# A change to a kernel

A Trainium2 kernel in raw Bass. Each change is traced through the code before it is run; then its result is given, and at the end why.

## The inputs

From the reference program:

~~~python
D_MODEL = 1024
BATCH = 1
SEQ = 1024
DEPTH = 2
DEC_BATCH = 1
DEC_SEQ = 64
PAST_LEN = 2048
CHUNK = 64
N_EVEN = (DEPTH + 1) // 2
N_ODD = DEPTH // 2
HEAD_DIM = 64
Q_BLOCK = 128
LN_EPS = 1e-5
ALPHA = (2 * DEPTH) ** 0.25
BETA = (8 * DEPTH) ** -0.25
D_FF = 4 * D_MODEL
A_HEADS = 8
A_KV_HEADS = 2
A_GROUP = A_HEADS // A_KV_HEADS
WINDOW = 128
WIN_CHUNKS = WINDOW // CHUNK
B_HEADS = 8
B_WIDTH = B_HEADS * HEAD_DIM
W_LORA = 64
A_LORA = 64
G_LORA = 128
B_COLS = 3 * B_WIDTH + W_LORA + A_LORA + G_LORA
RWKV_GN_EPS = 64e-5
C_HEADS = 4
C_VDIM = 2 * HEAD_DIM
C_WIDTH = C_HEADS * C_VDIM
D_HEADS = 8
D_KV_HEADS = 2
D_GROUP = D_HEADS // D_KV_HEADS
IDX_HEADS = 8
IDX_DIM = 64
TOPK_MAX = 256
EVEN_SPLIT = [A_HEADS * HEAD_DIM, A_KV_HEADS * HEAD_DIM, A_KV_HEADS * HEAD_DIM, B_COLS]
COLS_E = sum(EVEN_SPLIT)
COLS_O = sum(ODD_SPLIT)
D_MIX_E = A_HEADS * HEAD_DIM + B_WIDTH
D_MIX_O = C_WIDTH + D_HEADS * HEAD_DIM
kernel_name = 'chunk_streaming_hybrid_encoder_step'
~~~

The reference program's inputs, by name, type and shape:

~~~text
x_prompt: float32 [1, 1024, 1024]
x_sample: float32 [1, 64, 1024]
cache_a_k: float32 [1, 1, 128, 2, 64]
cache_a_v: float32 [1, 1, 128, 2, 64]
state_b_shift: float32 [1, 1, 1, 1792]
state_b_wkv: float32 [1, 1, 8, 64, 64]
cache_c_k: float32 [1, 1, 2048, 4, 2, 64]
cache_c_v: float32 [1, 1, 2048, 4, 128]
cache_d_k: float32 [1, 1, 2048, 2, 64]
cache_d_v: float32 [1, 1, 2048, 2, 64]
cache_d_kidx: float32 [1, 1, 2048, 64]
w_in_even: float32 [1, 1024, 2560]
sink_a: float32 [1, 8]
mu_b: float32 [1, 1792]
w0_b: float32 [1, 512]
w_up_b: float32 [1, 64, 512]
a0_b: float32 [1, 512]
a_up_b: float32 [1, 64, 512]
g_up_b: float32 [1, 128, 512]
k_k_b: float32 [1, 512]
k_a_b: float32 [1, 512]
r_k_b: float32 [1, 8, 64]
lnx_g_b: float32 [1, 512]
lnx_b_b: float32 [1, 512]
w_out_even: float32 [1, 1024, 1024]
w_in_odd: float32 [1, 1024, 2888]
lam_q1_c: float32 [1, 64]
lam_k1_c: float32 [1, 64]
lam_q2_c: float32 [1, 64]
lam_k2_c: float32 [1, 64]
subln_g_c: float32 [1, 128]
w_out_odd: float32 [1, 1024, 1024]
ln_mix_g: float32 [2, 1024]
ln_mix_b: float32 [2, 1024]
ln_ffn_g: float32 [2, 1024]
ln_ffn_b: float32 [2, 1024]
w_ff_up: float32 [2, 1024, 4096]
w_ff_down: float32 [2, 4096, 1024]
~~~

## The kernel

This version passes the check below. Parts that the changes do not touch are left out, as marked.

~~~python
import math
import numpy as np
# ... lines 3 to 12 stand in the diff
ACT = mybir.ActivationFunctionType
AX = mybir.AxisListType
D = 1024
KD = D // 128
TP = 1024
TS = 64
T = TP + TS
TB = T // 4
# ... lines 21 to 27 left out
FF = 4096
ALPHA = 4 ** 0.25
# ... lines 30 to 37 left out
ROWS = {}
# ... lines 39 to 41 left out
    ROWS[_n] = _at
# ... lines 43 to 53 left out
def constants():
# ... lines 55 to 69 left out
    for n in (1, 2, 4, 8, 16, 32):
        low = (p // (2 * n) == q // (2 * n)) & (p // n > q // n)
# ... lines 72 to 86 left out
class Steps:
    def __init__(self, nc, name, steps):
        self.sem, self.steps, self.at = nc.alloc_semaphore(name), list(steps), 0
    def step(self, name):
        assert self.steps[self.at % len(self.steps)] == name, (name, self.steps[self.at % len(self.steps)])
        self.at += 1
        return self.sem, 1
    def done(self, t, name):
        return t * len(self.steps) + self.steps.index(name) + 1
    def rounds(self, t):
        return t * len(self.steps)
def ds(start, n):
    return bass.ds(start, n) if not isinstance(start, int) else slice(start, start + n)
def repeat(engine, parts, body):
    for start, end in parts:
        if end - start == 1:
            body(start, start == 0)
        else:
            with engine.Fori(start, end) as i:
                body(i, False)
class Core:
    pass
def blocks4(ap):
    return ap.rearrange("p (b t) -> p b t", b=4)
def bank(m, b):
    return m.ps[:, b * 512:(b + 1) * 512]
def linear_out(m, buf):
# ... lines 114 to 168 stand in the diff
    return [(slot[:, 0:4], src[:, 0:4]), (slot[:, 4:8], src[:, 4:8])]
def grouped_columns(slot, w, base, a):
    return [(slot[:, :, 64 * g:64 * g + 64], w[:, :, base + 256 * g + 64 * a:base + 256 * g + 64 * a + 64])
# ... lines 172 to 212 stand in the diff
def project_out(m, name, w, mixed, grouped):
# ... lines 214 to 255 stand in the diff
                for b in range(4):
                    at = 2048 + b * 512
                    last = nc.tensor.matmul(m.ps[:, at:at + TB], m.c("mean"), sq[:, k % 2, b * TB:(b + 1) * TB],
                                            start=(k == 0), stop=(k == 7), skip_group_check=True)
                last.then_inc(*P.step(f"v{k}"))
        @block.vector
# ... lines 262 to 269 stand in the diff
            for k in range(8):
                nc.vector.tensor_tensor(m.x[:, k, :], m.x[:, k, :], rstd, ALU.mult).then_inc(*V.step(f"n{k}"))
        @block.scalar
        def _(act):
            for k in range(8):
# ... lines 275 to 277 left out
                nc.scalar.activation(sq[:, k % 2], m.x[:, k, :], ACT.Square).then_inc(*A.step(f"s{k}"))
            act.wait_ge(P.sem, P.done(0, "v7"))
            nc.scalar.activation(blocks4(rstd), linear_out(m, 1), ACT.Sqrt,
                                 bias=m.eps(0)).then_inc(*A.step("std"))
            for k in range(8):
                act.wait_ge(V.sem, V.done(0, f"n{k}"))
                nc.scalar.activation(m.x[:, k, :], m.x[:, k, :], ACT.Identity, scale=m.col(gain + k),
                                     bias=m.col(shift + k)).then_inc(*A.step(f"g{k}"))
def start(m):
    nc, io = m.nc, m.io
# ... lines 288 to 292 left out
    sample = nc.alloc_semaphore("sample_loaded")
# ... lines 294 to 300 left out
    with nc.Block() as block:
        @block.sync
        def _(sp):
            sp.dma_start(m.const, io["consts"][:, 0:m.nconst]).then_inc(consts, 16)
            sp.dma_start(natural[:, 0:8, :], io["x_prompt"][0].rearrange("(t p) d -> p t d", p=128))\
              .then_inc(prompt, 16)
            sp.dma_start(natural[0:TS, 8, :], io["x_sample"][0]).then_inc(sample, 16)
        @block.scalar
        def _(act):
            act.wait_ge(cleared, 1)
            n = 0
            for name, src, count in by_rows:
                act.dma_start(rows[ROWS[name]:ROWS[name] + count, :],
                              src[0].rearrange("(k p) -> k p", p=128)).then_inc(params, 16)
# ... lines 315 to 319 left out
            for name, src in (("mixg", "ln_mix_g"), ("mixb", "ln_mix_b"), ("ffng", "ln_ffn_g"), ("ffnb", "ln_ffn_b")):
                act.dma_start(rows[ROWS[name]:ROWS[name] + 16, :],
                              io[src].rearrange("l (k p) -> (l k) p", p=128)).then_inc(params, 16)
# ... lines 323 to 357 left out
def window_attention(m):
    nc, io = m.nc, m.io
# ... lines 360 to 371 left out
    top, low, total, sink_e, inv = (st[:, 8 * n:8 * n + 8] for n in range(5))
# ... lines 373 to 377 left out
    with nc.Block() as block:
# ... lines 379 to 390 left out
            sp.dma_start(rows(io["a_k_p"]), out_rows[:, 0, :]).then_inc(stored, 16)
            sp.dma_start(rows(io["a_k_s"])[64:128], out_rows[0:64, 1, :]).then_inc(stored, 16)
            sp.wait_ge(stored, 16 * 6)
# ... lines 394 to 399 stand in the diff
                nc.tensor.transpose(bank(m, bk)[0:n, 0:128], src, m.c("ident")).then_inc(*pre.step(name))
            for t in range(9):
                n = 128 if t < 8 else TS
# ... lines 403 to 410 left out
        def _(dve):
            for t in range(9):
                n = 128 if t < 8 else TS
                dve.wait_ge(pre.sem, pre.done(0, f"v{t}"))
                nc.vector.tensor_copy(vn[0:n, t, :], bank(m, t % 4)[0:n, 0:128]).then_inc(*prev.step(f"v{t}"))
            for name, bk, dst in (("kc", 4, kct), ("k7", 5, out_rows[:, 0, :]), ("k8", 6, out_rows[0:64, 1, :])):
                dve.wait_ge(pre.sem, pre.done(0, name))
                n = dst.shape[0]
                nc.vector.tensor_copy(dst, bank(m, bk)[0:n, 0:128]).then_inc(*prev.step(name))
    P = Steps(nc, "a_pe", ["scores", "pt0", "pt1", "out", "turn"])
    V = Steps(nc, "a_dve", [f"logits{h}" for h in range(8)] + ["max", "top", "low", "pt1", "sum", "inv", "norm"])
# ... lines 422 to 424 left out
    with nc.Block() as block:
        def rounds(engine, body):
# ... lines 427 to 431 left out
        def _(act):
            def body(t, first, sample):
# ... lines 434 to 437 left out
                nc.scalar.activation(qz[0:64, 0:4, 0:n], qs[0:64], ACT.Copy, scale=SCALE).then_inc(*A.step("q0"))
# ... lines 439 to 441 left out
                act.wait_ge(V.sem, V.done(t, "low"))
# ... lines 443 to 449 left out
                if first:
                    nc.scalar.activation(pt[:, 0:4, 1, :], move[:, :, 1, :], ACT.Copy).then_inc(*A.step("pt0"))
# ... lines 452 to 455 left out
                else:
                    nc.scalar.activation(pt[:, 0:4], move, ACT.Copy).then_inc(*A.step("pt0"))
# ... lines 458 to 464 left out
        def _(dve):
            def body(t, first, sample):
                a, _, z = keys(first, sample)
                dve.wait_ge(P.sem, P.done(t, "scores"))
                for h in range(8):
                    at = h * 256
                    nc.vector.scalar_tensor_tensor(
                        out=logits[:, h, a * 128:z], in0=m.c("distA")[:, a * 128:z],
                        scalar=-2.0 ** (-(h + 1)), in1=m.ps[:, at + a * 128:at + z],
                        op0=ALU.mult, op1=ALU.add).then_inc(*V.step(f"logits{h}"))
# ... lines 475 to 480 left out
                nc.vector.tensor_scalar(low, inv, -1.0, None, ALU.mult).then_inc(*V.step("low"))
# ... lines 482 to 503 left out
        def _(pe):
# ... lines 505 to 512 left out
            def body(t, first, sample):
# ... lines 514 to 552 left out
def rwkv_prepare(m):
    nc, io = m.nc, m.io
# ... lines 555 to 567 left out
    sg, cum, before, tmp = (m.arena[:, w + n * T:w + n * T + T] for n in range(4))
# ... lines 569 to 572 left out
    loaded = nc.alloc_semaphore("b_weights_loaded")
# ... lines 574 to 578 left out
        def _(sp):
            sp.dma_start(wa_up[0:64], io["w_up_b"][0]).then_inc(loaded, 16)
            sp.dma_start(wa_up[64:128], io["a_up_b"][0]).then_inc(loaded, 16)
            sp.dma_start(m.g_up, io["g_up_b"][0]).then_inc(loaded, 16)
            sp.wait_ge(S.sem, S.done(0, "last"))
            for n, out in enumerate(("b_shift_p", "b_shift_s")):
                sp.dma_start(io[out][0, 0, 0].rearrange("(k p) -> k p", p=128), lastr[14 * n:14 * n + 14, :])                  .then_inc(stored, 16)
            sp.wait_ge(stored, 32)
# ... lines 587 to 593 left out
                last = nc.vector.tensor_tensor(edge[:, a:b, 1], m.cols[:, ROWS["shift"] + a:ROWS["shift"] + b],
                                               p[:, at:at + b - a, TP], ALU.subtract)
# ... lines 596 to 607 left out
            nc.vector.tensor_copy(lastr[0:28, :], bank(m, 0)[0:28, 0:128]).then_inc(*S.step("last"))
        @block.tensor
        def _(pe):
            pe.wait_ge(S.sem, S.done(0, "edge"))
            nc.tensor.transpose(bank(m, 0)[0:28, 0:128], lastc, m.c("ident")).then_inc(S2, 1)
# ... lines 613 to 616 left out
    V = Steps(nc, "b_dve", ["kk", "kk2", "cum", "before", "ak", "k", "rk", "rkk", "rnorm", "kkn", "bon", "b",
                            "A", "K", "B", "pc"])
# ... lines 619 to 668 left out
            dve.wait_ge(S.sem, S.done(0, "last"))
# ... lines 670 to 706 left out
def rwkv_chunks(m):
    nc, io = m.nc, m.io
    w = m.chunk_at
    slot = {}
    for name in ("R", "A", "B", "K", "V", "Vn", "Bn", "Kn", "X0", "XT0", "XT1", "LT", "LkT", "MbT", "MkT", "T1"):
        slot[name] = m.arena[:, w:w + 512]
# ... lines 713 to 718 left out
    src = {"R": p[:, 4:8, :], "A": m.kk, "B": m.a, "K": p[:, 8:12, :], "V": p[:, 12:16, :]}
    LEVELS = (2, 4, 8, 16, 32)
    pairs = (("L", "A", "B"), ("LT", "B", "A"), ("LkT", "K", "A"), ("MbT", "B", "R"), ("MkT", "K", "R"))
# ... lines 722 to 725 left out
    V = Steps(nc, "w_dve", ["copyR", "copyA", "L", "X1", "LT", "XT1m", "XT1", "LkT", "MbT", "MkT"]
              + sum([[f"T{n}"] + ([f"X{n}"] if n < 32 else []) + [f"XT{n}"] for n in LEVELS], [])
              + ["U", "SA", "Sadd", "S"])
# ... lines 729 to 738 left out
        def _(pool):
            for n in ("R", "A", "B", "K", "V", "S"):
                last = nc.gpsimd.memset(slot[n], 0.0)
            last.then_inc(cleared, 1)
# ... lines 743 to 846 left out
    with nc.Block() as block:
# ... lines 848 to 862 left out
        def _(act):
            def between(engine):
                act.wait_ge(st_turn, 2)
                act.wait_ge(stored, 32 * 4)
            over_chunks(act, chunk_scalar, between)
# ... lines 868 to 890 left out
        def _(sp):
            sp.wait_ge(V.sem, V.rounds(NCHUNK))
            sp.wait_ge(P.sem, P.rounds(NCHUNK))
# ... lines 894 to 904 left out
def rwkv_finish(m):
# ... lines 906 to 909 left out
    V = Steps(nc, "e_dve", ["mean", "centred", "rstd", "normal", "bonus", "gated"])
    A = Steps(nc, "e_act", ["square", "std", "affine"])
    y = m.y
    with nc.Block() as block:
# ... lines 914 to 919 left out
        def _(pe):
            for h in range(4):
                if h:
                    pe.wait_ge(V.sem, V.done(h - 1, "gated"))
                sums(0, m.c("heads"), y[:, h], "mean")
                sums(2048, m.g_up[:, h * 128:h * 128 + 128], m.p[:, 19, :], "gate")
                pe.wait_ge(A.sem, A.done(h, "square"))
                sums(0, m.c("heads"), sq, "var")
        @block.vector
        def _(dve):
            for h in range(4):
# ... lines 931 to 936 left out
                nc.vector.tensor_tensor(y[:, h], y[:, h], tmp, ALU.subtract).then_inc(*V.step("centred"))
# ... lines 938 to 942 left out
                nc.vector.tensor_tensor(y[:, h], y[:, h], m.p[:, m.bonus[h], :], ALU.add).then_inc(*V.step("bonus"))
# ... lines 944 to 948 left out
        def _(act):
            for h in range(4):
                act.wait_ge(V.sem, V.done(h, "centred"))
                nc.scalar.activation(sq, y[:, h], ACT.Square).then_inc(*A.step("square"))
                act.wait_ge(P.sem, P.done(h, "var"))
                nc.scalar.activation(blocks4(tmp), linear_out(m, 0), ACT.Sqrt, bias=m.eps(2), scale=1.0 / HD)\
                    .then_inc(*A.step("std"))
                act.wait_ge(V.sem, V.done(h, "normal"))
                nc.scalar.activation(y[:, h], y[:, h], ACT.Identity, scale=m.col(ROWS["lnxg"] + h),
                                     bias=m.col(ROWS["lnxb"] + h)).then_inc(*A.step("affine"))
def turn_rows(m):
    nc, io = m.nc, m.io
# ... lines 961 to 963 left out
    m.vd = m.arena[:, w:w + 9 * 128].rearrange("p (t c) -> p t c", t=9)
    w += 9 * 128
    m.wn = m.arena[:, w:w + 72].rearrange("p (t h) -> p t h", t=9)
    w += 72
    m.odd_work = w
    rows = m.arena[:, w:w + 2 * 704].rearrange("p (s c) -> p s c", s=2)
# ... lines 970 to 972 left out
    V = Steps(nc, "r_dve", ["v", "rest"])
    stored = [nc.alloc_semaphore(f"r_stored{s}") for s in range(2)]
    lam_p = nc.alloc_semaphore("lambda_products")
    lam_e = nc.alloc_semaphore("lambda_exps")
# ... lines 977 to 982 stand in the diff
                n, c = n_of(t), slice(t * 128, t * 128 + n_of(t))
                if t >= 2:
# ... lines 985 to 1000 left out
        def _(act):
            act.wait_ge(lam_p, 2)
# ... lines 1003 to 1008 stand in the diff
                    .then_inc(*A.step("k"))
        @block.vector
        def _(dve):
# ... lines 1012 to 1014 left out
            nc.vector.tensor_reduce(m.lam[:, 0:2], m.lam_in[:, 0:4:2, :], AX.X, ALU.add).then_inc(lam_p, 1)
            dve.wait_ge(lam_e, 1)
            nc.vector.tensor_tensor(m.lam[:, 2:3], m.lam[:, 0:1], m.lam[:, 1:2], ALU.subtract).then_inc(lam_p, 1)
            dve.wait_ge(lam_p, 3)
            nc.vector.tensor_scalar(m.lam[:, 3:4], m.lam[:, 2:3], LAM_INIT, -1.0, ALU.add, ALU.mult)\
                .then_inc(lam_p, 1)
            for t in range(9):
                n, b = n_of(t), 3 * (t % 2)
# ... lines 1023 to 1028 stand in the diff
                nc.vector.tensor_copy(rows[0:n, t % 2, 512:640], r[0:n, 0:128])
                nc.vector.tensor_copy(m.vd[0:n, t, :], r[0:n, 128:256])
                nc.vector.tensor_copy(rows[0:n, t % 2, 640:704], r[0:n, 256:320])
# ... lines 1032 to 1034 left out
        def _(sp):
            for t in range(9):
                n = n_of(t)
                def out(name):
                    o = io[name + ("_p" if t < 8 else "_s")][0, 0]
                    if len(o.shape) == 4:
                        o = o.rearrange("s h m d -> s (h m d)")
                    elif len(o.shape) == 3:
# ... lines 1043 to 1046 left out
                for name, src in (("c_k", rows[0:n, t % 2, 0:512]), ("c_v", m.vn[0:n, t, :]),
                                  ("d_k", rows[0:n, t % 2, 512:640]), ("d_v", m.vd[0:n, t, :]),
                                  ("d_kidx", rows[0:n, t % 2, 640:704])):
                    sp.dma_start(out(name), src).then_inc(stored[t % 2], 16)
            sp.wait_ge(stored[0], 16 * 5 * 5)
            sp.wait_ge(stored[1], 16 * 5 * 4)
def odd_attention(m):
    nc, io = m.nc, m.io
    w = m.odd_work
    def room(n):
        nonlocal w
        w += n
        assert w <= m.limit, w
        return m.arena[:, w - n:w]
# ... lines 1061 to 1084 left out
    relu = probs[:, 0:2048].rearrange("p (s k) -> p s k", s=4)
    low, inv, best, lam_rows = small[:, 0:2], small[:, 8:16], small[:, 16:24], small[:, 24:25]
    total = small[:, 32:48].rearrange("p (s c) -> p s c", s=2)
    top = small[:, 48:50]
    PT_BANK, TURN_BANK, OUT_BANK = 5, 4, 7
    mix = room(128)
    idle = m.om[:, 5:6]
    class Family:
        def __init__(self, name, units):
            self.units, self.rounds = units, 0
            self.V = {h: Steps(nc, f"{name}_dve{h}", ["max", "low"]) for h in units}
            self.N = Steps(nc, f"{name}_norm", ["inv", "lam", "part", "norm"])
            self.Q = {h: Steps(nc, f"{name}_q{h}", ["q"]) for h in units}
            self.E = {h: Steps(nc, f"{name}_exp{h}", ["exp"]) for h in units}
            self.P = {h: Steps(nc, f"{name}_scores{h}", ["scores"]) for h in units}
            self.O = {h: Steps(nc, f"{name}_out{h}", ["out"]) for h in units}
# ... lines 1101 to 1103 left out
    loaded, fresh = nc.alloc_semaphore("cache_loaded"), nc.alloc_semaphore("cache_fresh")
    index_q, index_made, index_relu, index_read = (
        nc.alloc_semaphore(f"index_{n}") for n in ("queries", "made", "relu", "read"))
    summed, joined = nc.alloc_semaphore("index_summed"), nc.alloc_semaphore("index_joined")
    corner, selected = nc.alloc_semaphore("index_corner"), nc.alloc_semaphore("index_selected")
    rows_made, rows_turned = nc.alloc_semaphore("outputs_turned"), nc.alloc_semaphore("outputs_moved")
    ready = nc.alloc_semaphore("o_ready")
# ... lines 1111 to 1114 left out
        def _(pool):
            for a in (q.rearrange("p h q -> p (h q)"), q_s, qi.rearrange("p h q -> p (h q)"),
                      qi_s.rearrange("p b q -> p (b q)"), on_d):
                nc.gpsimd.memset(a, 0.0)
        @block.sync
        def _(sp):
            c = io["consts"]
            sp.dma_start(probs[:, 0:TP], c[:, CONST["distP"][0]:CONST["distP"][0] + TP]).then_inc(dist_loaded, 16)
            sp.dma_start(both, c[:, CONST["both"][0]:CONST["both"][0] + 128]).then_inc(dist_loaded, 16)
            sp.dma_start(on[:, 0, 0:128], c[:, CONST["corner"][0]:CONST["corner"][0] + 128]).then_inc(dist_loaded, 16)
            sp.wait_ge(free, 1)
            sp.dma_start(probs, c[:, CONST["distS"][0]:CONST["distS"][0] + LS]).then_inc(dist_loaded, 16)
# ... lines 1127 to 1152 left out
    def queries(qt, kind):
# ... lines 1154 to 1156 left out
        tiles = -(-t.nk // 128)
# ... lines 1158 to 1161 left out
        t.load = t.sample and kind == "C"
        t.ahead = 4 if t.load else 0
        t.per = len(t.f.units) * len(t.groups) + t.ahead
# ... lines 1165 to 1175 left out
        t.pieces = [(s, b, n) for s in range(heads) for b, n in t.blocks]
# ... lines 1177 to 1181 left out
    def scores(pe, t, i, h):
# ... lines 1183 to 1190 left out
        first = 0 if t.sample else TP - 128 - t.qt * 128
# ... lines 1192 to 1223 left out
        at, width = (0, 128) if t.sample else (h * 128, 128) if t.kind == "C" else (h * 64, 64)
# ... lines 1225 to 1241 left out
        if after and h in after[0].f.units and not after[0].load:
# ... lines 1243 to 1250 left out
        if after and h in after[0].f.units and after[0].load:
# ... lines 1252 to 1255 left out
    def load_queries(act, t, i, h):
# ... lines 1257 to 1260 left out
        src = flat(p[:, ds(i + t.qtile, 1), t.cols])
# ... lines 1262 to 1279 left out
        act.wait_ge(t.f.V[h].sem, t.f.V[h].done(r, "low"))
# ... lines 1281 to 1284 left out
    def move_group(act, t, i, h, local, a, z):
        act.wait_ge(turned, i * t.per + (t.turned + local + 1))
        full = min(z, t.nk // 128)
        src = bank(m, bank_of(t, local, i)).rearrange("p (t q) -> p t q", t=4)
# ... lines 1289 to 1301 left out
    def normalise(dve, t, i):
        r = i + t.round
        N, last = t.f.N, t.f.units[-1]
# ... lines 1305 to 1319 left out
        o, dst = bank(m, OUT_BANK), on[:, t.number % 2, :]
        def scaled(out, src, by):
# ... lines 1322 to 1336 left out
    def turn_outputs(pe, t):
# ... lines 1338 to 1340 left out
        src = on_d if t.sample and t.kind == "D" else on[:, t.number % 2, :]
# ... lines 1342 to 1350 left out
    def move_outputs(act, t):
        act.wait_ge(rows_made, t.number + 1)
        src = heads4(bank(m, TURN_BANK))[:, :, 0:t.n]
# ... lines 1354 to 1479 left out
    with nc.Block() as block:
        @block.tensor
        def _(pe):
            for before, run in runs:
# ... lines 1484 to 1491 left out
                def body(t, i, after):
                    for h in t.f.units:
                        unit_tensor(pe, t, i, h, after)
# ... lines 1495 to 1497 left out
        def _(act):
            for before, run in runs:
# ... lines 1500 to 1510 left out
                def body(t, i, after):
# ... lines 1512 to 1528 left out
        def _(dve):
            for before, run in runs:
# ... lines 1531 to 1537 left out
                def body(t, i, after):
                    for h in t.f.units[1:]:
                        maximum(dve, t, i, h)
                    if after:
                        maximum(dve, *after, 0)
                    normalise(dve, t, i)
                    if t.topk:
                        select(dve, t.topk, t.done, i)
# ... lines 1546 to 1548 left out
        def _(sp):
# ... lines 1550 to 1555 left out
            for h in range(2):
                sp.dma_start(cache_rows[:, :, 64 * h:64 * h + 64], ki).then_inc(loaded, 16)
            sp.wait_ge(index_made, sample_index.base + len(sample_index.pieces))
            sp.dma_start(cache_rows, ck[:, :, 0:128]).then_inc(loaded, 16)
            sp.dma_start(v_s[:, 0:NPT, :], cv[:, :, 0:128]).then_inc(loaded, 16)
            with sp.Fori(1, 4) as i:
                sp.wait_ge(g.P[0].sem, i)
                sp.dma_start(cache_rows, ck[:, :, ds(i * 128, 128)]).then_inc(loaded, 16)
                sp.wait_ge(g.O[0].sem, i)
                sp.dma_start(v_s[:, 0:NPT, :], cv[:, :, ds(i * 128, 128)]).then_inc(loaded, 16)
            sp.wait_ge(g.P[0].sem, 4)
            sp.dma_start(cache_rows, io["cache_d_k"][0, 0].rearrange("(t p) g d -> p t (g d)", p=128))\
              .then_inc(loaded, 16)
            sp.wait_ge(g.O[0].sem, 4)
            sp.dma_start(v_s[:, 0:NPT, :], io["cache_d_v"][0, 0].rearrange("(t p) g d -> p t (g d)", p=128))\
              .then_inc(loaded, 16)
def diff_finish(m):
# ... lines 1573 to 1575 left out
    gain = m.arena[:, w + 2 * T:w + 2 * T + 129]
    ones = gain[:, 1:129]
    P, V, A = Steps(nc, "f_pe", ["sum"]), Steps(nc, "f_dve", ["rstd", "normal"]), Steps(nc, "f_act", ["sq", "std"])
    ready = nc.alloc_semaphore("f_ready")
    with nc.Block() as block:
        @block.tensor
        def _(pe):
            pe.wait_ge(ready, 1)
            for h in range(4):
                pe.wait_ge(A.sem, A.done(h, "sq"))
                for b in range(4):
                    last = nc.tensor.matmul(m.ps[:, b * 512:b * 512 + TB], ones, sq[:, b * TB:(b + 1) * TB],
                                            start=True, stop=True)
                last.then_inc(*P.step("sum"))
        @block.scalar
        def _(act):
            for h in range(4):
                nc.scalar.activation(sq, m.p[:, h, :], ACT.Square).then_inc(*A.step("sq"))
                act.wait_ge(P.sem, P.done(h, "sum"))
                if h:
                    act.wait_ge(V.sem, V.done(h - 1, "normal"))
                nc.scalar.activation(blocks4(rstd), linear_out(m, 0), ACT.Sqrt, bias=m.eps(0)).then_inc(*A.step("std"))
        @block.vector
        def _(dve):
            nc.vector.memset(ones, 1.0 / 128)
            nc.vector.tensor_scalar(gain[:, 0:1], m.col(ROWS["subln"]), 1.0 - LAM_INIT, None, ALU.mult)\
                .then_inc(ready, 1)
            dve.wait_ge(ready, 1)
# ... lines 1604 to 1609 left out
def store(m):
    nc, io = m.nc, m.io
# ... lines 1612 to 1614 left out
    with nc.Block() as block:
        @block.tensor
        def _(pe):
            for t in range(9):
                n = 128 if t < 8 else TS
                if t >= 2:
                    pe.wait_ge(moved, t - 1)
                for k in range(8):
                    at = (t % 2) * 1024 + k * 128
                    last = nc.tensor.transpose(m.ps[0:n, at:at + 128], m.x[:, k, t * 128:t * 128 + n], m.c("ident"))
                last.then_inc(turned, 1)
        @block.vector
        def _(dve):
            for t in range(9):
                n = 128 if t < 8 else TS
                dve.wait_ge(turned, t + 1)
                if t >= 2:
                    dve.wait_ge(stored[t % 2], 16 * (t // 2))
                nc.vector.tensor_copy(rows[0:n, t % 2, :], m.ps[0:n, (t % 2) * 1024:(t % 2) * 1024 + 1024])\
                    .then_inc(moved, 1)
        @block.sync
        def _(sp):
            for t in range(9):
                sp.wait_ge(moved, t + 1)
                out = io["y_prompt"][0, t * 128:t * 128 + 128] if t < 8 else io["y_sample"][0]
                sp.dma_start(out, rows[0:128 if t < 8 else TS, t % 2, :]).then_inc(stored[t % 2], 16)
            sp.wait_ge(stored[0], 16 * 5)
            sp.wait_ge(stored[1], 16 * 4)
def build(nc, io, until=99):
# ... lines 1644 to 1650 stand in the diff
        at[0] += n
        return m.arena[:, at[0] - n:at[0]]
    m.nconst = CONST["distP"][0]
    m.const = room(m.nconst)
    m.cols = room(128)
    m.sink = room(8)
    m.lam_in = room(256).rearrange("p (v d) -> p v d", v=4)
    m.lam = room(8)
    m.om = room(8)
# ... lines 1660 to 1665 stand in the diff
    m.work = after_x
# ... lines 1667 to 1673 stand in the diff
    m.work += 512
    rwkv_prepare(m)
# ... lines 1676 to 1699 stand in the diff
        "g_up_b", "k_k_b", "k_a_b", "r_k_b", "lnx_g_b", "lnx_b_b", "w_out_even", "w_in_odd", "lam_q1_c", "lam_k1_c",
        "lam_q2_c", "lam_k2_c", "subln_g_c", "w_out_odd", "ln_mix_g", "ln_mix_b", "ln_ffn_g", "ln_ffn_b",
        "w_ff_up", "w_ff_down"]
_OUTS = [("y_prompt", (1, TP, D)), ("y_sample", (1, TS, D)),
# ... lines 1704 to 1713 left out
    arrays, io = {}, {}
# ... lines 1715 to 1717 left out
        io[name] = nc.dram_tensor(f"in_{name}", a.shape, F32, kind="ExternalInput").ap()
    arrays["in_consts"] = constants()
    io["consts"] = nc.dram_tensor("in_consts", (128, NCONST), F32, kind="ExternalInput").ap()
    for name, shape in _OUTS:
        io[name] = nc.dram_tensor(f"out_{name}", shape, F32, kind="ExternalOutput").ap()
# ... lines 1723 to 1725 left out
~~~

## The check

Each version is built for the chip and then run in the instruction-level simulator with its race detector on. The run must end, and the outputs must be finite and agree with the reference within bounds. A version can fail by a data race, a semaphore race, a deadlock, NaN or inf, wrong values, a read of memory that it has not written, or a refusal by the build. The simulator fills memory that was never written with NaN and refuses most reads of bytes that still belong to an earlier tile.

## Change 1, to the kernel above

~~~diff
--- before.py
+++ after.py
@@ -3,10 +3,7 @@
 import concourse.bass as bass
 from concourse import mybir
 F32 = mybir.dt.float32
-F16 = mybir.dt.float16
-BF16 = mybir.dt.bfloat16
-F16 = mybir.dt.float16
-BF16 = mybir.dt.bfloat16
+F32R = mybir.dt.float32r
 F16 = mybir.dt.float16
 BF16 = mybir.dt.bfloat16
 ALU = mybir.AluOpType
@@ -114,55 +111,119 @@
     return m.ps[:, buf * 2048:(buf + 1) * 2048].rearrange("p (b t) -> p b t", b=4)[:, :, 0:TB]
 def heads4(ap):
     return ap.rearrange("p (h c) -> p h c", h=4)
-def linear(m, name, tiles, pieces, loads, ndma, parts, rhs, evacuate, on_vector=False):
+SLOTS = 4
+HIGHS = 2
+RING = (SLOTS + HIGHS) * 1024
+def rounded(m, ap):
+    size = math.prod(ap.shape[1:])
+    key = (ap.offset, size)
+    if key not in m.rounded:
+        m.rounded[key] = m.nc.alloc_sbuf_tensor_at(f"rounded_{ap.offset}_{size}", [128, size], F32R,
+                                                   offset=m.arena_at + 4 * ap.offset)
+    whole = m.rounded[key][:, 0:size]
+    return whole if len(ap.shape) == 2 else whole.rearrange("p (k c) -> p k c", k=ap.shape[1])
+class Ring:
+    def __init__(self, m):
+        nc, self.m = m.nc, m
+        self.loaded = [nc.alloc_semaphore(f"weights_loaded{s}") for s in range(SLOTS)]
+        self.weights_high = nc.alloc_semaphore("weights_high")
+        self.weights_split = nc.alloc_semaphore("weights_split")
+        self.used = nc.alloc_semaphore("weights_used")
+        self.freed = nc.alloc_semaphore("linear_freed")
+        self.x_high, self.x_split = nc.alloc_semaphore("operand_high"), nc.alloc_semaphore("operand_split")
+        self.next = (0, 0, 0, 0)
+    def begin(self, at, ndma, pieces, tiles):
+        self.pieces, self.loads, self.operands, self.tiles = self.next
+        self.ndma = ndma
+        self.next = (self.pieces + pieces, self.loads + pieces // SLOTS * ndma * 16,
+                     self.operands + 8, self.tiles + tiles)
+        arena = self.m.arena
+        self.low = arena[:, at:at + SLOTS * 1024].rearrange("p (s k c) -> p s k c", s=SLOTS, k=8)
+        self.high = arena[:, at + SLOTS * 1024:at + RING].rearrange("p (s k c) -> p s k c", s=HIGHS, k=8)
+        return self
+    def load(self, sp, at, u, first, pairs):
+        if not first or u >= SLOTS:
+            sp.wait_ge(self.used, at + (self.pieces + u + 1 - SLOTS))
+        for dst, src in pairs(self.low[:, u % SLOTS]):
+            sp.dma_start(dst, src).then_inc(self.loaded[u % SLOTS], 16)
+    def split(self, dve, at, fills, u, first):
+        nc, m = self.m.nc, self.m
+        low, high = self.low[:, u % SLOTS], self.high[:, u % HIGHS]
+        dve.wait_ge(self.loaded[u % SLOTS], fills * 16 * self.ndma + (self.loads + (u // SLOTS + 1) * 16 * self.ndma))
+        if not first or u >= HIGHS:
+            dve.wait_ge(self.used, at + (self.pieces + u + 1 - HIGHS))
+        nc.vector.tensor_copy(rounded(m, high), low).then_inc(self.weights_high, 1)
+        dve.wait_ge(self.weights_high, at + (self.pieces + u + 1))
+        nc.vector.tensor_tensor(rounded(m, low), low, rounded(m, high), ALU.subtract).then_inc(self.weights_split, 1)
+    def multiply(self, pe, at, u, x_high, x_low, ready=None):
+        nc, m = self.m.nc, self.m
+        pe.wait_ge(self.weights_split, at + (self.pieces + u + 1))
+        low, high = self.low[:, u % SLOTS], self.high[:, u % HIGHS]
+        for k in range(8):
+            if ready:
+                ready(k)
+            terms = ((high, x_high), (high, x_low), (low, x_high))
+            for n, (w, x) in enumerate(terms):
+                for b in range(4):
+                    out = (u % 2) * 2048 + b * 512
+                    last = nc.tensor.matmul(
+                        m.ps[:, out:out + TB], rounded(m, w)[:, k, :], rounded(m, x(k))[:, b * TB:(b + 1) * TB],
+                        start=(k == 0 and n == 0), stop=(k == 7 and n == 2), skip_group_check=True)
+        last.then_inc(self.used, 1)
+def linear(m, name, tiles, loads, ndma, parts, operand, evacuate, on_vector=False):
     nc = m.nc
-    per = 4 if pieces == 1 else 2
+    per = 4
     rounds = tiles // per
-    each = per * pieces // 4
-    ring = m.arena[:, m.ring:m.ring + 4096].rearrange("p (s k c) -> p s k c", s=4, k=8)
-    loaded = [nc.alloc_semaphore(f"{name}_loaded{s}") for s in range(4)]
-    used = nc.alloc_semaphore(f"{name}_used")
-    freed = nc.alloc_semaphore(f"{name}_freed")
-    inner = nc.alloc_semaphore(f"{name}_inner")
+    ring = m.linears.begin(m.ring, ndma, tiles, tiles)
+    high = m.high.rearrange("p (k t) -> p k t", k=8)
     with nc.Block() as block:
         @block.sync
         def _(sp):
             def fill(i, first):
-                for c in range(per * pieces):
-                    if not first or c >= 4:
-                        sp.wait_ge(used, i * per * pieces + c - 3)
-                    for dst, src in loads(i, c // pieces, c % pieces, ring[:, c % 4]):
-                        sp.dma_start(dst, src).then_inc(loaded[c % 4], 16)
+                for u in range(per):
+                    ring.load(sp, i * per, u, first, lambda slot: loads(i, u, slot))
             repeat(sp, parts, fill)
         @block.tensor
         def _(pe):
             def multiply(i, first):
                 for u in range(per):
                     if not first or u >= 2:
-                        pe.wait_ge(freed, i * per + u - 1)
-                    for c in range(pieces):
-                        g = u * pieces + c
-                        pe.wait_ge(loaded[g % 4], (i * each + g // 4 + 1) * 16 * ndma)
-                        for b in range(4):
-                            at = (u % 2) * 2048 + b * 512
-                            for k in range(8):
-                                last = nc.tensor.matmul(
-                                    m.ps[:, at:at + TB], ring[:, g % 4, k, :],
-                                    rhs(c * 8 + k)[:, b * TB:(b + 1) * TB],
-                                    start=(c == 0 and k == 0), stop=(c == pieces - 1 and k == 7),
-                                    skip_group_check=True)
-                        last.then_inc(used, 1)
+                        pe.wait_ge(ring.freed, i * per + (ring.tiles + u - 1))
+                    ready = (lambda k: pe.wait_ge(ring.x_split, ring.operands + k + 1)) if first and u == 0 else None
+                    ring.multiply(pe, i * per, u, lambda k: high[:, k, :], operand, ready)
             repeat(pe, [(0, 1), (1, rounds)], multiply)
-        def leave(engine):
-            def tile(i, first):
+        def leave(engine, i, u):
+            engine.wait_ge(ring.used, i * per + (ring.pieces + u + 1))
+            evacuate(engine, i * per + u, linear_out(m, u % 2)).then_inc(ring.freed, 1)
+        @block.scalar
+        def _(act):
+            for k in range(8):
+                nc.scalar.activation(rounded(m, high[:, k, :]), operand(k), ACT.Copy).then_inc(ring.x_high, 1)
+            if not on_vector:
+                repeat(act, [(0, 1), (1, rounds)], lambda i, first: [leave(act, i, u) for u in range(per)])
+        @block.vector
+        def _(dve):
+            def body(i, first):
                 for u in range(per):
-                    engine.wait_ge(used, (i * per + u + 1) * pieces)
-                    evacuate(engine, i * per + u, linear_out(m, u % 2), inner).then_inc(freed, 1)
-            repeat(engine, [(0, 1), (1, rounds)], tile)
-        if on_vector:
-            block.vector(leave)
-        else:
-            block.scalar(leave)
+                    ring.split(dve, i * per, i, u, first)
+                    if first and u == 0:
+                        for k in range(8):
+                            dve.wait_ge(ring.x_high, ring.operands + k + 1)
+                            nc.vector.tensor_tensor(rounded(m, operand(k)), operand(k), rounded(m, high[:, k, :]),
+                                                    ALU.subtract)\
+                                .then_inc(ring.x_split, 1)
+                    if on_vector and not (first and u == 0):
+                        if u:
+                            leave(dve, i, u - 1)
+                        else:
+                            leave(dve, i - 1, per - 1)
+            repeat(dve, [(0, 1), (1, rounds)], body)
+            if on_vector:
+                leave(dve, rounds - 1, per - 1)
+def join(m, pool, joined):
+    high = m.high.rearrange("p (k t) -> p k t", k=8)
+    for k in range(8):
+        m.nc.gpsimd.tensor_tensor(m.x[:, k, :], rounded(m, m.x[:, k, :]), rounded(m, high[:, k, :]), ALU.add).then_inc(joined, 1)
 def weight_view(w):
     return w.rearrange("(k p) c -> p k c", p=128)
 def halves(slot, src):
@@ -172,41 +233,41 @@
             for g in range(2)]
 def project_even(m):
     w = weight_view(m.io["w_in_even"][0])
-    def loads(i, u, c, slot):
+    def loads(i, u, slot):
         if isinstance(i, int) and i == 0:
             return grouped_columns(slot, w, 0, u)
         if isinstance(i, int):
             at = (512, 640, 2304, 2432)[u]
             return halves(slot, w[:, :, at:at + 128])
         return halves(slot, w[:, :, ds(i * 512 + (256 + 128 * u), 128)])
-    def evacuate(act, tile, out, inner):
+    def evacuate(act, tile, out):
         return m.nc.scalar.activation(blocks4(tile_of(m.p, tile)), out, ACT.Copy)
-    linear(m, "in0", 20, 1, loads, 2, [(0, 1), (1, 4), (4, 5)], lambda k: m.x[:, k, :], evacuate)
+    linear(m, "in0", 20, loads, 2, [(0, 1), (1, 4), (4, 5)], lambda k: m.x[:, k, :], evacuate)
 def tile_of(p, tile):
     if isinstance(tile, int):
         return p[:, tile, :]
     return p[:, ds(tile, 1), :].rearrange("p a t -> p (a t)")
 def project_odd(m):
     w = weight_view(m.io["w_in_odd"][0])
-    def loads(i, u, c, slot):
+    def loads(i, u, slot):
         if isinstance(i, int) and i == 3:
             return grouped_columns(slot, w, 1536, u)
         if isinstance(i, int) and i == 5:
             if u == 1:
                 return [(slot[:, :, 0:64], w[:, :, 2816:2880]), (slot[:, :, 64:128], w[:, :, 2816:2880])]
             if u == 3:
-                return halves(slot[:, :, 0:8], w[:, :, 2880:2888])
+                return [(slot[:, :, 0:8], w[:, :, 2880:2888]), (slot[:, :, 8:128], w[:, :, 0:120])]
             at = {0: 2048, 2: 2176}[u]
             return halves(slot, w[:, :, at:at + 128])
         if isinstance(i, int) and i == 4:
             return halves(slot, w[:, :, 2304 + 128 * u:2304 + 128 * u + 128])
         return halves(slot, w[:, :, ds(i * 512 + 128 * u, 128)])
-    def evacuate(act, tile, out, inner):
+    def evacuate(act, tile, out):
         return m.nc.scalar.activation(blocks4(tile_of(m.p, tile)), out, ACT.Copy)
-    linear(m, "in1", 24, 1, loads, 2, [(0, 1), (1, 3), (3, 4), (4, 5), (5, 6)], lambda k: m.x[:, k, :],
+    linear(m, "in1", 24, loads, 2, [(0, 1), (1, 3), (3, 4), (4, 5), (5, 6)], lambda k: m.x[:, k, :],
            evacuate)
 def add_residual(m):
-    def evacuate(dve, tile, out, inner):
+    def evacuate(dve, tile, out):
         x = blocks4(tile_of(m.x, tile))
         return m.nc.vector.scalar_tensor_tensor(out=x, in0=x, scalar=ALPHA, in1=out, op0=ALU.mult, op1=ALU.add)
     return evacuate
@@ -214,42 +275,116 @@
     rows = w.rearrange("(k p) c -> p k c", p=128)
     plain = 4 - grouped
     by_group = w[128 * grouped:128 * grouped + 512, :].rearrange("(g a d) c -> g d a c", g=2, a=4)
-    def loads(i, u, c, slot):
+    def loads(i, u, slot):
         cols = ds(i * 512 + 128 * u, 128)
         return [(slot[0:64, grouped:grouped + 4], by_group[0][:, :, cols]),
                 (slot[64:128, grouped:grouped + 4], by_group[1][:, :, cols]),
                 (slot[:, plain:plain + 4], rows[:, plain:plain + 4, cols])]
-    linear(m, name, 8, 1, loads, 3, [(0, 1), (1, 2)], lambda k: mixed[k], add_residual(m), on_vector=True)
+    linear(m, name, 8, loads, 3, [(0, 1), (1, 2)], mixed, add_residual(m), on_vector=True)
 def mlp(m, layer):
+    nc = m.nc
+    QUARTERS = FF // D
     up = weight_view(m.io["w_ff_up"][layer])
-    down = m.io["w_ff_down"][layer].rearrange("(q k p) c -> q p k c", k=8, p=128)
-    hidden = m.arena[:, m.work:m.work + 32 * T].rearrange("p (f t) -> p f t", f=32)
-    def square(act, tile, out, inner):
-        h = tile_of(hidden, tile)
-        m.nc.scalar.activation(blocks4(h), out, ACT.Relu).then_inc(inner, 1)
-        act.wait_ge(inner, 1)
-        act.wait_ge(inner, tile + 1)
-        return m.nc.scalar.activation(h, h, ACT.Square)
-    m.ring = m.work + 32 * T
-    linear(m, f"up{layer}", 32, 1, lambda i, u, c, slot: halves(slot, up[:, :, ds(i * 512 + 128 * u, 128)]), 2,
-           [(0, 1), (1, 8)], lambda k: m.x[:, k, :], square)
-    linear(m, f"down{layer}", 8, 4,
-           lambda i, u, c, slot: halves(slot, down[c][:, :, ds(i * 256 + 128 * u, 128)]), 2,
-           [(0, 1), (1, 4)], lambda k: hidden[:, k, :], add_residual(m), on_vector=True)
-def layer_norm(m, name, gain, shift):
+    down = m.io["w_ff_down"][layer].rearrange("(r p) c -> p r c", p=128)
+    w = m.work
+    m.acc, high, hidden, hidden_high = (m.arena[:, w + n * 8 * T:w + (n + 1) * 8 * T]
+                                        .rearrange("p (k t) -> p k t", k=8) for n in range(4))
+    assert w + 32 * T + RING <= m.limit
+    ring = m.linears.begin(w + 32 * T, 2, 64, 0)
+    relu, added, squared, hidden_rounded, hidden_split, scaled = m.mlp_sems
+    had = layer * FF // 128
+    scaled_before = layer * 8
+    quarters = [(0, 1), (1, QUARTERS)]
+    with nc.Block() as block:
+        @block.sync
+        def _(sp):
+            def fill(q, first):
+                for u in range(8):
+                    ring.load(sp, q * 16, u, first,
+                              lambda slot: halves(slot, up[:, :, ds(q * D + 128 * u, 128)]))
+                for u in range(8):
+                    ring.load(sp, q * 16, 8 + u, first,
+                              lambda slot: halves(slot, down[:, ds(q * 8, 8), 128 * u:128 * u + 128]))
+            repeat(sp, quarters, fill)
+        @block.gpsimd
+        def _(pool):
+            for k in range(8):
+                nc.gpsimd.tensor_scalar(m.acc[:, k, :], m.x[:, k, :], ALPHA, None, ALU.mult).then_inc(scaled, 1)
+        @block.tensor
+        def _(pe):
+            def multiply(q, first):
+                for u in range(8):
+                    if u >= 2:
+                        pe.wait_ge(relu, q * 8 + (had + u - 1))
+                    elif not first:
+                        pe.wait_ge(added, q * 8 + (had + u - 1))
+                    ready = (lambda k: pe.wait_ge(ring.x_split, ring.operands + k + 1)) if first and u == 0 else None
+                    ring.multiply(pe, q * 16, u, lambda k: high[:, k, :], lambda k: m.x[:, k, :], ready)
+                for u in range(8):
+                    if u >= 2:
+                        pe.wait_ge(added, q * 8 + (had + u - 1))
+                    else:
+                        pe.wait_ge(relu, q * 8 + (had + 7 + u))
+                    ready = (lambda k: pe.wait_ge(hidden_split, q * 8 + (had + k + 1))) if u == 0 else None
+                    ring.multiply(pe, q * 16, 8 + u, lambda k: hidden_high[:, k, :], lambda k: hidden[:, k, :], ready)
+            repeat(pe, quarters, multiply)
+        @block.scalar
+        def _(act):
+            for k in range(8):
+                nc.scalar.activation(rounded(m, high[:, k, :]), m.x[:, k, :], ACT.Copy).then_inc(ring.x_high, 1)
+            def square(q, first):
+                for u in range(8):
+                    act.wait_ge(ring.used, q * 16 + (ring.pieces + u + 1))
+                    nc.scalar.activation(blocks4(hidden[:, u, :]), linear_out(m, u % 2), ACT.Relu)\
+                        .then_inc(relu, 1)
+                    act.wait_ge(relu, q * 8 + (had + u + 1))
+                    nc.scalar.activation(hidden[:, u, :], hidden[:, u, :], ACT.Square).then_inc(squared, 1)
+            repeat(act, quarters, square)
+        @block.vector
+        def _(dve):
+            def split_hidden(q, u):
+                dve.wait_ge(squared, q * 8 + (had + u + 1))
+                nc.vector.tensor_copy(rounded(m, hidden_high[:, u, :]), hidden[:, u, :]).then_inc(hidden_rounded, 1)
+                dve.wait_ge(hidden_rounded, q * 8 + (had + u + 1))
+                nc.vector.tensor_tensor(rounded(m, hidden[:, u, :]), hidden[:, u, :],
+                                        rounded(m, hidden_high[:, u, :]),
+                                        ALU.subtract).then_inc(hidden_split, 1)
+            def add(q, u):
+                dve.wait_ge(ring.used, q * 16 + (ring.pieces + 9 + u))
+                acc = blocks4(m.acc[:, u, :])
+                nc.vector.tensor_tensor(acc, acc, linear_out(m, u % 2), ALU.add).then_inc(added, 1)
+            def body(q, first):
+                for u in range(16):
+                    ring.split(dve, q * 16, q * 4, u, first)
+                    if first and u == 0:
+                        for k in range(8):
+                            dve.wait_ge(ring.x_high, ring.operands + k + 1)
+                            dve.wait_ge(scaled, scaled_before + k + 1)
+                            nc.vector.tensor_tensor(rounded(m, m.x[:, k, :]), m.x[:, k, :], rounded(m, high[:, k, :]),
+                                                    ALU.subtract).then_inc(ring.x_split, 1)
+                    if 1 <= u <= 8:
+                        split_hidden(q, u - 1)
+                    elif u:
+                        add(q, u - 9)
+                    elif not first:
+                        add(q - 1, 7)
+            repeat(dve, quarters, body)
+            add(QUARTERS - 1, 7)
+def layer_norm(m, name, gain, shift, source=None):
     nc = m.nc
     P = Steps(nc, f"{name}_pe", ["mean"] + [f"v{k}" for k in range(8)])
     V = Steps(nc, f"{name}_dve", [f"c{k}" for k in range(8)] + ["rstd"] + [f"n{k}" for k in range(8)])
     A = Steps(nc, f"{name}_act", [f"s{k}" for k in range(8)] + ["std"] + [f"g{k}" for k in range(8)])
     sq = m.arena[:, m.work:m.work + 2 * T].rearrange("p (s t) -> p s t", s=2)
     rstd = m.arena[:, m.work + 2 * T:m.work + 3 * T]
+    source = m.x if source is None else source
     with nc.Block() as block:
         @block.tensor
         def _(pe):
             for b in range(4):
                 for k in range(8):
                     last = nc.tensor.matmul(m.ps[:, b * 512:b * 512 + TB], m.c("mean"),
-                                            m.x[:, k, b * TB:(b + 1) * TB], start=(k == 0), stop=(k == 7))
+                                            source[:, k, b * TB:(b + 1) * TB], start=(k == 0), stop=(k == 7))
             last.then_inc(*P.step("mean"))
             for k in range(8):
                 pe.wait_ge(A.sem, A.done(0, f"s{k}"))
@@ -262,8 +397,8 @@
         def _(dve):
             dve.wait_ge(P.sem, P.done(0, "mean"))
             for k in range(8):
-                x = blocks4(m.x[:, k, :])
-                nc.vector.tensor_tensor(x, x, linear_out(m, 0), ALU.subtract).then_inc(*V.step(f"c{k}"))
+                nc.vector.tensor_tensor(blocks4(m.x[:, k, :]), blocks4(source[:, k, :]), linear_out(m, 0),
+                                        ALU.subtract).then_inc(*V.step(f"c{k}"))
             dve.wait_ge(A.sem, A.done(0, "std"))
             nc.vector.reciprocal(rstd, rstd).then_inc(*V.step("rstd"))
             dve.wait_ge(V.sem, V.done(0, "rstd"))
@@ -394,6 +529,7 @@
         @block.gpsimd
         def _(pool):
             nc.gpsimd.memset(qz, 0.0)
+            join(m, pool, m.joined)
         @block.tensor
         def _(pe):
             def turn(bk, src, n, name):
@@ -977,6 +1113,9 @@
     WSCALE = SCALE * 8 ** -0.5
     n_of = lambda t: 128 if t < 8 else TS
     with nc.Block() as block:
+        @block.gpsimd
+        def _(pool):
+            join(m, pool, m.joined)
         @block.tensor
         def _(pe):
             for t in range(9):
@@ -1003,6 +1142,8 @@
             nc.scalar.activation(m.lam[:, 0:2], m.lam[:, 0:2], ACT.Exp).then_inc(lam_e, 1)
             for t in range(9):
                 act.wait_ge(P.sem, P.done(t, "k"))
+                if t == 0:
+                    act.wait_ge(m.joined, 8 + 1)
                 if t >= 2:
                     act.wait_ge(stored[t % 2], 16 * 5 * (t // 2))
                 nc.scalar.activation(rows[0:n_of(t), t % 2, 0:512], bank(m, 3 * (t % 2))[0:n_of(t), :], ACT.Copy)\
@@ -1023,6 +1164,8 @@
                 dve.wait_ge(P.sem, P.done(t, "v"))
                 nc.vector.tensor_copy(m.vn[0:n, t, :], bank(m, b + 1)[0:n, :]).then_inc(*V.step("v"))
                 dve.wait_ge(P.sem, P.done(t, "rest"))
+                if t == 0:
+                    dve.wait_ge(m.joined, 8 + 1)
                 if t >= 2:
                     dve.wait_ge(stored[t % 2], 16 * 5 * (t // 2))
                 r = bank(m, b + 2)
@@ -1644,7 +1787,9 @@
     m = Core()
     m.nc, m.io = nc, io
     columns = 53200
+    m.arena_at = (nc.sbuf_base + 31) // 32 * 32
     m.arena = nc.alloc_sbuf_tensor("arena", [128, columns], F32)
+    m.rounded = {}
     m.ps = nc.alloc_psum_tensor("psum", [128, 4096], F32)
     at = [0]
     def room(n):
@@ -1660,6 +1805,10 @@
     m.c = lambda name: m.const[:, CONST[name][0]:CONST[name][0] + CONST[name][1]]
     m.eps = lambda n: m.c("eps")[:, n:n + 1]
     m.col = lambda n: m.cols[:, n:n + 1]
+    m.linears = Ring(m)
+    m.joined = nc.alloc_semaphore("x_joined")
+    m.mlp_sems = [nc.alloc_semaphore(f"mlp_{n}") for n in ("relu", "added", "squared", "hidden_high", "hidden_split", "scaled")]
+    room(-at[0] % 8)
     m.x = room(KD * T).rearrange("p (k t) -> p k t", k=KD)
     after_x = at[0]
     m.limit = columns
@@ -1667,7 +1816,8 @@
     start(m)
     m.p = m.arena[:, after_x:after_x + 21 * T].rearrange("p (k t) -> p k t", k=21)
     m.work = after_x + 21 * T
-    m.ring = m.work
+    m.ring, m.high = m.work, m.arena[:, columns - 8 * T:columns]
+    assert m.ring + RING <= columns - 8 * T
     project_even(m)
     window_attention(m)
     m.state = m.arena[:, m.work:m.work + 512]
@@ -1676,24 +1826,27 @@
     rwkv_chunks(m)
     rwkv_finish(m)
     m.ring = m.work
-    project_out(m, "out0", io["w_out_even"][0], [m.p[:, k, :] for k in range(8)], 0)
+    project_out(m, "out0", io["w_out_even"][0], lambda k: m.p[:, k, :], 0)
     layer_norm(m, "ln0", ROWS["mixg"], ROWS["mixb"])
     m.work = after_x
     mlp(m, 0)
-    layer_norm(m, "ln1", ROWS["ffng"], ROWS["ffnb"])
+    m.work += 8 * T
+    layer_norm(m, "ln1", ROWS["ffng"], ROWS["ffnb"], m.acc)
     m.p = m.arena[:, after_x:after_x + 24 * T].rearrange("p (k t) -> p k t", k=24)
     m.work = after_x + 24 * T
     m.ring = m.work
+    assert m.ring + RING <= columns - 8 * T
     project_odd(m)
     turn_rows(m)
     odd_attention(m)
     diff_finish(m)
     m.ring = m.work
-    project_out(m, "out1", io["w_out_odd"][0], [m.p[:, k, :] for k in (0, 1, 2, 3, 12, 13, 14, 15)], 4)
+    project_out(m, "out1", io["w_out_odd"][0], lambda k: m.p[:, k if k < 4 else 8 + k, :], 4)
     layer_norm(m, "ln2", ROWS["mixg"] + 8, ROWS["mixb"] + 8)
     m.work = after_x
     mlp(m, 1)
-    layer_norm(m, "ln3", ROWS["ffng"] + 8, ROWS["ffnb"] + 8)
+    m.work += 8 * T
+    layer_norm(m, "ln3", ROWS["ffng"] + 8, ROWS["ffnb"] + 8, m.acc)
     store(m)
 _INS = ["x_prompt", "x_sample", "cache_a_k", "cache_a_v", "state_b_shift", "state_b_wkv", "cache_c_k", "cache_c_v",
         "cache_d_k", "cache_d_v", "cache_d_kidx", "w_in_even", "sink_a", "mu_b", "w0_b", "w_up_b", "a0_b", "a_up_b",
~~~

### Trace

1. Hunks, in the diff's order.
   - dtypes: duplicates dropped, `F32R` added.
   - `rounded`, `Ring`, `linear`, `join`: float32r aliases of arena columns, a ring of 4 low and 2 high slots (6144 columns), persistent semaphores, 3 matmuls per k and bank, and the operand split in place.
   - `project_even`, `project_odd`, `project_out`: new signatures; unit 3 of round 5 now fills its whole slot.
   - `mlp`: up and down merged into 4 quarters with `acc`, `high`, `hidden`, `hidden_high`.
   - `layer_norm`: takes a `source`.
   - `window_attention`, `turn_rows`: a GpSimd `join`, and in the latter two waits on `m.joined`.
   - `build`: `arena_at`, `m.high` at the arena's end, padding, asserts, `m.work += 8 * T`.

2. Aliases. `offset=m.arena_at + 4 * ap.offset` uses the column of a slice that starts at partition 0. Every call has Python integer indices, so keys are static. `(offset, size)` separates a 1024-column slot from a 1088-column tile. `arena_at` is taken just before the arena is allocated, rounded up to 32. Each matmul operand has a float32r writer: `tensor_copy` or ACT Copy for high, `tensor_tensor` subtract for low. GpSimd touches only SBUF in `join` and in `acc`, which its lack of PSUM access permits.

3. Ring counts. A linear adds `tiles` pieces, `pieces // 4 * ndma * 16` per load semaphore, 8 operands and `tiles` frees. For in0: 20 pieces, 5 fills of 32 = 160 per slot. For out0: 8 pieces, 2 fills of 48 = 96, and `loads` returns three pairs. For mlp: 64 pieces, 16 fills of 32 = 512 per slot, and `fills = q*4` plus `u // 4` counts 4 per quarter. Each `load` yields exactly `ndma` DMAs, grouped columns and unit 3 included. All totals agree.

4. Can a slot be refilled while read? Piece u waits `used >= pieces+u-3`, meaning piece u-4 has finished on the PE. The PE had waited `weights_split`, which DVE raised after its own wait on the full load. So the next DMA is behind both readers, and no two fills of one slot are in flight together. High slot u%2 waits `used >= pieces+u-1`, so piece u-2 is finished. The copy's result is guarded by `weights_high` before the subtract reads it, as the Trainium skill's DVE page demands for a same-engine read after write.

5. Operand split. ACT writes `high[k]` and raises `x_high`; DVE waits k+1 and overwrites `operand(k)`; PE waits `x_split`. ACT's read therefore precedes the overwrite, and high is visible to PE through DVE. In mlp DVE also waits `scaled`, so GpSimd's read of x into `acc` is finished too.

6. Deadlock in `linear` with evacuation on DVE? Body u does split(u), which needs piece u-2, then leave(u-1), which needs piece u-1. Piece u-1 needs freed of tile u-3, done by leave(u-3) in body u-2. Round 1, u=0 leaves (0,3); after the bodies `leave(dve, 1, 3)` closes tile 7. PE waits freed `tiles+g-1` for tile g, which is tile g-2's release. No cycle.

7. mlp, PE side. Up tile u uses PSUM half u%2; down passes 8+u, the same parity. Up u=0 of q=1 waits `added >= had+7`, tile 6 of quarter 0; u=1 waits 8. Down u=0 waits `relu >= had+q*8+7`, tile 6; u=1 waits 8. Down u=2 waits `added >= had+q*8+1`. Each is the last reader of the half about to be written, so no bank is shared between an engine reading and the PE writing.

8. mlp, DVE order. Bodies 1 to 8 split hidden 0 to 7; body 8 first needs piece 6, then hidden 7 after piece 7. Down 0 then has split 8 and all eight hidden tiles. Body 9 adds down 0. Body 15 adds down 6; body 0 of the next quarter needs piece 14, then adds down 7. Up 0 of that quarter needs only down 6's add. After q=3 the final `add(3, 7)` follows. Every wait has its producer earlier. `had = 32*layer`, and relu, squared, added and hidden counts rise by 8 a quarter, 32 a layer.

9. Is hidden overwritten early? ACT's Relu of quarter q waits for piece u of q, which the PE finishes after all of quarter q-1's down pieces; the TensorE page says matmuls complete in program order. DVE's writes of `hidden_high` wait on `squared`, behind the same point. `acc[u]` is re-read by DVE a quarter later, after a `used` that followed `added`. GpSimd's initial write is covered by the eight `scaled` waits in the first body.

10. `layer_norm`: PE takes means of `acc`, DVE writes x from `acc` minus mean after `P.done("mean")`; later steps use x as before. `m.work += 8 * T` moves `sq` and `rstd` past `acc`. `mlp` needs `after_x+34816+6144 <= 53200`, so `after_x <= 12240`; the assertion on the odd ring, `after_x+26112+6144 <= 44496`, gives the same limit. The constants' offset is left out, so the total cannot be formed.

11. Does x return before it is needed? in0 leaves x as the low part, and `join` in the next block adds `high` back; out0's residual comes blocks later. in1 likewise before out1. out0 and out1 destroy p instead, and nothing printed reads p after them until it is redefined. Two rounded parts keep about twice the mantissa of one, so the sum loses little.

12. Is `m.high` (44496 to 53200) overwritten during a join? In `turn_rows`, taking `vn` as 9*512 = 4608 columns (its line is left out), `rows` begins at work+4608+1152+72 = work+5832 and ends at work+7240. With work at most 38352 that is at most 45592. The wait `m.joined >= 9` means the second join's k=0 is done, freeing 44496 to 45584. Both writers of `rows` wait, and later t follow them on the same engines; `vn` and `vd` end by 44112. The 8 columns beyond matter only if `after_x` is exactly 12240, which no printed line decides. The skill requires waiting on completion, and the increment sits on the add itself.

13. In `window_attention` the first block's buffers begin at work, at most 35088, so at least 9408 columns lie below `m.high`. Printed buffers (`vn`, `out_rows`, `qz` about 1024) are small against that; their exact places are left out. The wait 9 in `turn_rows` counts this block's eight increments correctly.

14. Uninitialised data: unit 3 of round 5 loads columns 0:8 from 2880 and 8:128 from `w[:, :, 0:120]`, so the whole-slot `tensor_copy` reads only loaded bytes. The surplus outputs are finite.

15. No fault follows from the printed lines. The riskiest access is the write of `rows` over `m.high` in `turn_rows`, closed by `act.wait_ge(m.joined, 8 + 1)` and its DVE twin except at one extreme layout. The next risk is a data race in unseen placements, then a build rule on float32r. The forecast is a pass.

Verdict before the run: it passes the check (chance of passing: 76 in 100).

### Result

The version passed the check.

## Why change 1 passed

A near version read memory that it had not written, or went out of bounds:

~~~text
RuntimeError: Attempt to read data for sbuf tensor arena (id: 6) accessed memory that's potentially conflicting with
  - rounded_41192_1024_8958 (line 121, 
~~~

From that version to this one:

~~~diff
--- before.py
+++ after.py
@@ -257,5 +257,5 @@
                 return [(slot[:, :, 0:64], w[:, :, 2816:2880]), (slot[:, :, 64:128], w[:, :, 2816:2880])]
             if u == 3:
-                return halves(slot[:, :, 0:8], w[:, :, 2880:2888])
+                return [(slot[:, :, 0:8], w[:, :, 2880:2888]), (slot[:, :, 8:128], w[:, :, 0:120])]
             at = {0: 2048, 2: 2176}[u]
             return halves(slot, w[:, :, at:at + 128])
~~~

The easiest place to break was the last unit of `project_odd`. `split` does `nc.vector.tensor_copy(rounded(m, high), low)` over a whole slot of 8 × 128 = 1024 columns, and the same bytes carry a second name after `nc.vector.tensor_tensor(rounded(m, low), ...)`. `split` may read a slot again as `arena` only where it has been rewritten under that name.

The near version loaded only `slot[:, :, 0:8]` for round 5, unit 3. The other 120 columns of each k still held the rounded low part of the piece four earlier, so the whole-slot read ran into it. The message names `arena` and `rounded_41192_1024`, a slot-sized alias. It likely is slot 3 of the odd ring: 41192 − 3072 = 38120 for the ring, and 38120 − 26112 = 12008 for `after_x`, a multiple of 8.

The passing line adds `(slot[:, :, 8:128], w[:, :, 0:120])`. That fills the slot and still makes two DMAs, as `ndma` 2 requires. The deciding rule, that the simulator refuses most reads of bytes that still belong to an earlier tile, this `tensor_copy`'s among them, comes from the check and the message. What the stale columns would do on a chip was not run.

The trace in hindsight. Step 14 decided it: the added DMA lets the whole-slot `tensor_copy` read "only loaded bytes". It spoke of uninitialised data; the near version's columns had been written, but belonged to the rounded alias.



Step 12's extreme layout needs `after_x` 12240. If the named alias is slot 3 and `vn` is as step 12 takes it, `after_x` is 12008 and `rows` ends at 38120 + 7240 = 45360, below 45584.

Step 13 rested on left-out placements and step 11 on an estimate of precision; the pass settles both for this simulator run.

To carry over. Where a change makes an engine read a whole slot that is also written under a second tensor name, check that every load, the short last one included, rewrites all of the slot with the same number of DMAs.
